# A change to a kernel

A Trainium2 kernel in raw Bass. Each change is traced through the code before it is run; then its result is given, and at the end why.

## The inputs

From the reference program:

~~~python
D_MODEL = 1024
BATCH = 1
SEQ = 512
DEPTH = 2
DEC_BATCH = 8
DEC_SEQ = 1
PAST_LEN = 2048
PAGE_SIZE = 128
N_A_LAYERS = DEPTH // 2
N_B_LAYERS = DEPTH - N_A_LAYERS
GROUP_CH = 16
N_GROUPS = D_MODEL // GROUP_CH
STATE_P = 64
DT_MIN = 0.001
DT_MAX = 0.1
N_HEADS = 16
HEAD_NOPE = 64
HEAD_ROPE = 32
HEAD_V = 64
KV_RANK = 256
Q_RANK = 384
ROPE_BASE = 10000.0
Q_BLOCK = 128
D_FF = 2816
FFN_RES = 0.5
EPS = 1e-6
NEG_BIG = -1e30
kernel_name = "yoco_s5_mla_macaron_step"
~~~

The reference program's inputs, by name, type and shape:

~~~text
x_prompt: float32 [1, 512, 1024]
x_sample: float32 [8, 1, 1024]
state_s5_re: float32 [1, 8, 64, 64]
state_s5_im: float32 [1, 8, 64, 64]
cache_ckv: float32 [160, 128, 256]
cache_kpe: float32 [160, 128, 32]
page_table: int32 [8, 16]
ffn_norm: float32 [2, 2, 1024]
ffn_w_gate: float32 [2, 2, 1024, 2816]
ffn_w_up: float32 [2, 2, 1024, 2816]
ffn_w_down: float32 [2, 2, 2816, 1024]
mix_norm: float32 [2, 1024]
s5_a_re: float32 [1, 64, 64]
s5_a_im: float32 [1, 64, 64]
s5_log_dt: float32 [1, 64]
s5_b_re: float32 [1, 64, 64, 16]
s5_b_im: float32 [1, 64, 64, 16]
s5_c_re: float32 [1, 64, 16, 64]
s5_c_im: float32 [1, 64, 16, 64]
s5_d: float32 [1, 1024]
s5_w_glu_v: float32 [1, 1024, 1024]
s5_w_glu_g: float32 [1, 1024, 1024]
mla_w_dq: float32 [1, 1024, 384]
mla_q_norm: float32 [1, 384]
mla_w_uq: float32 [1, 384, 16, 96]
mla_qn_norm: float32 [1, 64]
mla_qr_norm: float32 [1, 32]
mla_w_o: float32 [1, 1024, 1024]
kv_in_norm: float32 [1024]
kv_w_dkv: float32 [1024, 288]
kv_c_norm: float32 [256]
kv_kpe_norm: float32 [32]
kv_w_uk: float32 [256, 16, 64]
kv_w_uv: float32 [256, 16, 64]
~~~

## The kernel

This version passes the check below. Parts that the changes do not touch are left out, as marked.

~~~python
import math
from contextlib import ExitStack
import numpy as np
import concourse.bass as bass
from concourse import mybir
F32 = mybir.dt.float32
F32R = mybir.dt.float32r
I32 = mybir.dt.int32
BF16 = mybir.dt.bfloat16
ALU = mybir.AluOpType
ACT = mybir.ActivationFunctionType
AX = mybir.AxisListType
P = 128
D = 1024
KD = D // P
SEQ = 512
NB = 8
TOK = SEQ + NB
# ... lines 19 to 26 left out
NS = 64
# ... lines 28 to 33 left out
NH = 16
DN = 64
DR = 32
DQ = DN + DR
DV = 64
R = 256
RT = R // P
QR = 384
QT = QR // P
# ... lines 43 to 65 left out
S_STEPS = (3, 2, 1, 0)
T_STEPS = ((0, (0,)), (512, (1,)), (896, (2, 3)))
Q_POS = (0, 2, 1, 3)
NQT = 3 * NH // 4
Q_ORDER = [NH // 2 + g for g in range(NH // 4)] + list(range(NH // 2))
NSS = len(S_STEPS)
# ... lines 72 to 76 left out
def constants():
# ... lines 78 to 95 left out
    for h in range(4):
        c[:, C_INR + 2 * NH - 4 + h] = (q // DR == h) / DR
# ... lines 98 to 113 left out
def plan():
# ... lines 115 to 134 left out
    for _ in range(KD):
        s.add("wo", KD)
    ffn("ffn11")
    return s
class Chain:
    def __init__(self, eng, sem):
        self.eng, self.sem, self.n = eng, sem, 0
    def __call__(self, ins):
        self.n = self.n + 1
        ins.then_inc(self.sem, 1)
        self.eng.wait_ge(self.sem, self.n)
def yoco_step(nc, inp, out):
# ... lines 147 to 150 left out
    with ctx:
        def take(scope, *tensors):
            return [scope.enter_context(nc.sbuf_tensor(*t)) for t in tensors]
        def sem(name):
            return ctx.enter_context(nc.semaphore(name))
        with ExitStack() as end:
            yo, yso = take(end, ("yo", [P, 4, D], F32), ("yso", [NB, D], F32))
        with ExitStack() as s:
            ue, use = take(s, ("ue", [P, 2, L, QP, NCH], F32), ("use", [P, 2, QP, NB], F32))
        xh, xl = take(ctx, ("xh", [P, KD, TOK], F32R), ("xl", [P, KD, TOK], F32R))
        x, sq, ta, tb, cst, gain, cT, kpT, ones, epsc, sd, rstd, rstc, rbc = take(
            ctx, ("x", [P, KD, TOK], F32), ("sq", [P, 2, TOK], F32), ("ta", [P, 2, TOK], F32),
            ("tb", [P, 2, TOK], F32), ("cst", [P, C_COLS], F32), ("gain", [P, G_ROWS], F32),
            ("cT", [P, RT, TOK], F32), ("kpT", [P, TOK], F32), ("ones", [P, P], F32), ("epsc", [P, 1], F32),
            ("sd", [P, 2 * QTR], F32), ("rstd", [P, QTR], F32), ("rstc", [P, 2 * QTR], F32), ("rbc", [P, TOK], F32))
        raw = take(ctx, *[(f"raw{j}", [P, HF * P], F32) for j in range(2)])
        wh = take(ctx, *[(f"wh{j}", [P, HF * P], F32R) for j in range(2)])
        wl = take(ctx, *[(f"wl{j}", [P, HF * P], F32R) for j in range(2)])
        lpw, fcm, lst, pt = take(ctx, ("lpw", [NG, 2, L, NS], F32), ("fcm", [NG, 2, NS], F32),
                                 ("lst", [P, 2, 4, NPAIR], F32), ("pt", [1, NB * NPG], I32))
        with ExitStack() as s:
            xin, xsin, grow = take(s, ("xin", [P, 4, D], F32), ("xsin", [NB, D], F32),
                                        ("grow", [P, P], F32))
        with ExitStack() as s:
            hh, hl = take(s, ("hh", [P, NF, TOK], F32R), ("hl", [P, NF, TOK], F32R))
        with ExitStack() as s:
            u, xs, bz, cz, s0, sn, lpz, fz = take(
# ... lines 178 to 180 left out
            with ExitStack() as a:
                bnat, be, bp, wb, pr = take(
                    a, ("bnat", [P, 2, NPAIR, GC], F32), ("be", [P, 2, KD, P], F32), ("bp", [P, L, 2, NS], F32),
                    ("wb", [P, 2, L, 2, P], F32), ("pr", [P, 2, L * NS], F32))
            with ExitStack() as c:
                cp, ct, bt, kt, cpt = take(
                    c, ("cp", [P, 2, 2, L * NS], F32), ("ct", [P, 2, L + 1, 2, P], F32), ("bt", [P, 2, 2, P], F32),
                    ("kt", [P, L, P], F32), ("cpt", [P, 2, L * NS], F32))
        with ExitStack() as s:
            kpad, ckf, kpf, kw, cko, cks = take(s, ("kpad", [P, 35, TOK], F32), ("ckf", [P, RT, TOK], F32),
                                                ("kpf", [P, TOK], F32), ("kw", [P, RT + 1, TOK], F32),
                                                ("cko", [P, 4, R + DR], F32), ("cks", [NB, R + DR], F32))
        with ExitStack() as s:
            qlat, qpe, snew = take(s, ("qlat", [P, RT, NB, HP], F32), ("qpe", [P, NB, 4, HP], F32),
                                   ("snew", [NB, NB, HP], F32))
            with ExitStack() as m:
                qq, chh, chl = take(m, ("qq", [P, NQT, TOK], F32), ("chh", [P, RT, TOK], F32R),
                                    ("chl", [P, RT, TOK], F32R))
                with ExitStack() as a:
                    cqf, cqh, cql, qsq, uk, ukT = take(
# ... lines 201 to 208 stand in the diff
                uv, cb, kb, cbT, kbT, mb, nmb, lb, pb, pbT, ob, mrow, lrow, grow1, nrow, trow, own_s, own_w = take(
                    m, ("uv", [P, RT, NH * DV], F32), ("cb", [P, 2, NPG, R], F32), ("kb", [P, 2, NPG, DR], F32),
                    ("cbT", [P, RT, PAST], F32), ("kbT", [P, 4, P], F32), ("mb", [P, NB], F32), ("nmb", [P, NB], F32),
                    ("lb", [P, NB], F32), ("pb", [P, KB], F32), ("pbT", [P, NQ, P], F32), ("ob", [P, NB, R], F32),
                    ("mrow", [NB, NQ, HP], F32), ("lrow", [NB, NQ, HP], F32), ("grow1", [NB, HP], F32),
                    ("nrow", [NB, HP], F32), ("trow", [NB, HP], F32), ("own_s", [NB, HP], F32), ("own_w", [NB, NB, HP], F32))
        ps = ctx.enter_context(nc.psum_tensor("ps", [P, 8, 512], F32))
        xsm = tb[:, 0, 0:2 * NPAIR * NB].rearrange("p (r n b) -> p r n b", r=2, n=NPAIR)
        nwt, wsel = (tb[:, i, 0:NB * HP].rearrange("p (b h) -> p b h", b=NB) for i in range(2))
        def prm(j, n=1):
            src, j = (cT[0:NG].rearrange("p r t -> p (r t)"), j) if j < 16 else (kpT[0:NG, :], j - 16)
# ... lines 220 to 227 left out
        w_in = [sem("w_in0"), sem("w_in1")]
        w_hi, w_lo, w_used = sem("w_hi"), sem("w_lo"), sem("w_used")
        x_in = [sem(f"x_in{j}") for j in range(5)]
        c_in, g_in, p_in, g_zero, filled = sem("c_in"), sem("g_in"), sem("p_in"), sem("g_zero"), sem("filled")
        id_in, gf_in, x_free = sem("ident_in"), sem("ffn_gain_in"), sem("x_free")
        g_tr, g_rdy, x_tr, x_upd, sq_rdy, ss_done = (sem(n) for n in ("g_tr", "g_rdy", "x_tr", "x_upd", "sq_rdy", "ss_done"))
        std_rdy, rstd_rdy, rb_rdy = sem("std_rdy"), sem("rstd_rdy"), sem("rb_rdy")
        xn_rdy, xh_rdy, xl_rdy = sem("xn_rdy"), sem("xh_rdy"), sem("xl_rdy")
        f_sig, f_g, f_u, f_t, f_h, f_hi, f_lo, g_sig = (sem(n) for n in ("f_sig", "f_g", "f_u", "f_t", "f_h", "f_hi", "f_lo", "g_sig"))
        m_zero, d_o2, t_in, s_cz, s_ue, s_uz = sem("mla_zero"), sem("dec_o_head"), sem("trig_in"), sem("s5_ct_zero"), sem("s5_u_blocks"), sem("s5_u_zero")
        s_cpi, s_lam = sem("s5_cp_im"), sem("s5_lam_done")
        dch, ach, gch = sem("dch"), sem("ach"), sem("gch")
        pa, pd, pe_p = sem("par_act"), sem("par_dve"), sem("par_pe")
        s_in, s_tr, s_u, s_z, s_be, s_mu, s_e, s_ev, s_bb, s_bp, s_wb, s_x, s_xe = (sem("s5_" + n) for n in (
            "in", "tr", "u", "zero", "be", "mu", "lam", "lam_sb", "bb", "bp", "wb", "x", "x_sb"))
        s_sn, s_cp, s_ctp, s_ct, s_kp, s_k, s_yp, s_y1, s_y2, s_y3, s_y4 = (sem("s5_" + n) for n in (
            "sample", "cp", "ct_ps", "ct", "k_ps", "k", "y_ps", "y", "y_sq", "y_arg", "y_sig"))
        s_fp, s_fe, s_fo = sem("s5_fin_ps"), sem("s5_fin"), sem("s5_fin_out")
        k_ev, k_n, k_rot, k_rdy, k_ch, k_cl, k_op, k_oe, k_out = (sem("kv_" + n) for n in (
            "copied", "norm", "rot", "rdy", "hi", "lo", "out_ps", "out_sb", "out"))
        q_c, q_p, q_ev, q_ss, q_sd, q_rs, q_rb, q_n, q_rot, q_rdy = (sem("q_" + n) for n in (
# ... lines 249 to 256 stand in the diff
                                      "logw", "w", "w_norm", "w_ps", "lat_ps", "fin", "of", "oh", "ol"))
        y_tr, y_sb, y_out = sem("y_tr"), sem("y_sb"), sem("y_out")
        UPD = {"load": 0, "ffn00": 8, "glu": 16, "ffn01": 24, "ffn10": 32, "wo": 40, "ffn11": 48}
        SQ = {"load": 0, "ffn00": 8, "glu": 16, "ffn01": 24, "c": 32, "kp": 34, "ffn10": 35, "dq": 43, "wo": 46}
        HID = {"ffn00": 0, "ffn01": NF, "ffn10": 2 * NF, "ffn11": 3 * NF}
        NORM = {"ffn00": 1, "s5": 2, "ffn01": 3, "kv": 4, "ckv": 5, "mla": 6, "dq": 7, "ffn11": 8}
        GEN = {"ffn00": 0, "glu": 8, "ffn01": 16, "kv": 24, "ffn10": 32, "mla": 40, "ffn11": XQ + QT}
        GAIN = {"ffn00": G_FFN[0][0], "s5": G_MIX[0], "ffn01": G_FFN[0][1], "kv": G_KV, "ffn10": G_FFN[1][0],
# ... lines 265 to 267 left out
        XF = {"glu": 0, "kv": KD - 1, "wo": 2 * (KD - 1)}
        LAYER = {"ffn00": (0, 0), "ffn01": (0, 1), "ffn10": (1, 0), "ffn11": (1, 1)}
        KV = at["kv"]
        DQ0, UQ0, PR0, WO0 = at["dq"], at["uq"], at["quad"], at["wo"]
        def halves(ap):
            return ap.rearrange("p (h t) -> p h t", h=2)
        def banks(b, rows=P):
            return ps[0:rows, b:b + 2, 0:HALF]
# ... lines 276 to 283 left out
        HALVES, SPLIT = pieces([(0, HALF), (HALF, TOK)]), pieces([(0, SEQ), (SEQ, TOK)])
        def query_cols(par):
            def part(first, width, at_):
                def of_(buf, as_read=False):
                    rows = buf[par][:, 0:QT * 4 * DQ].rearrange("p (k m) -> p k m", k=QT)
                    if as_read:
                        return rows.rearrange("p k (h d) -> p k h d", d=DQ)[:, :, :, first:first + width]
                    return rows[:, :, at_:at_ + 4 * width].rearrange("p k (h d) -> p k h d", d=width)
                return of_
            def rotary(b):
                def of_(buf, as_read=False):
                    rows = buf[par][:, 0:QT * 4 * DQ].rearrange("p (k m) -> p k m", k=QT)
                    if as_read:
                        return rows.rearrange("p k (a b d) -> p k a b d", a=2, b=2)[:, :, :, b, DN:DQ]
                    return rows[:, :, 4 * DN + 2 * b * DR:4 * DN + 2 * (b + 1) * DR].rearrange("p k (a d) -> p k a d", a=2)
                return of_
            return part(0, DN, 0), rotary(0), rotary(1)
# ... lines 301 to 310 left out
        def prob(i, h, t):
            w = P * (t + 1)
            if i % 2:
                at_ = (1152, 896, 512, 0)[t]
                return pp[:, h, at_:at_ + w]
# ... lines 316 to 341 left out
        def _(sp):
            sp.dma_start(xsin[:, :], inp["x_sample"][:, 0, :]).then_inc(x_in[4], 16)
            def load_x(j):
                sp.dma_start(xin[:, :, 256 * j:256 * j + 256],
                             inp["x_prompt"][0].rearrange("(t p) d -> p t d", p=P)[:, :, 256 * j:256 * j + 256]).then_inc(x_in[j], 16)
            def load(n, par, src, nk, width=P):
                if not (isinstance(n, int) and n < 2):
                    sp.wait_ge(w_lo, n - 1)
                sp.dma_start(raw[par][:, 0:nk * width].rearrange("p (k m) -> p k m", m=width), src).then_inc(w_in[par], 16)
            def ffn(name):
# ... lines 352 to 356 left out
                def stage1(f, n):
                    load(n, par, gate[:, :, bass.ds(f * P, P)], KD)
                    load(n + 1, 1 - par, up[:, :, bass.ds(f * P, P)], KD)
                if name == "ffn00":
                    load_x(0)
                    load_x(1)
                    load(0, 0, gate[:, :, 0:P], KD)
                    load_x(2)
                    load_x(3)
                    load(1, 1, up[:, :, 0:P], KD)
                else:
                    stage1(0, b)
                with sp.Fori(1, NF) as f:
                    stage1(f, f * 2 + b)
                with sp.Fori(0, KD) as d:
                    for half in range(2):
                        load(d * 2 + (b + 2 * NF + half), (b + half) % 2, down[:, half * HF:half * HF + HF, bass.ds(d * P, P)], HF)
# ... lines 374 to 377 left out
            load(b, b % 2, gv[:, :, 0:P], KD)
            load(b + 1, (b + 1) % 2, gg[:, :, 0:P], KD)
            sp.wait_ge(x_upd, UPD["ffn00"] + KD)
            for r, nm_ in enumerate(("re", "im")):
                sp.dma_start(bnat[:, r, :, :], inp[f"s5_b_{nm_}"][0].rearrange("(n h) p c -> (h p) n c", h=2)).then_inc(s_in, 16)
                sp.dma_start(cz[:, r, :, :], inp[f"s5_c_{nm_}"][0].rearrange("(t g) c p -> (g c) t p", g=8)).then_inc(s_in, 16)
                for j in range(2):
                    sp.dma_start(s0r[:, 2 * r + j, :], inp[f"state_s5_{nm_}"][0, 4 * j:4 * j + 4].rearrange(
                        "b (n h) p -> (b n) (h p)", h=2)).then_inc(s_in, 16)
            with sp.Fori(1, KD) as d:
                load(d * 2 + b, b % 2, gv[:, :, bass.ds(d * P, P)], KD)
                load(d * 2 + (b + 1), (b + 1) % 2, gg[:, :, bass.ds(d * P, P)], KD)
            ffn("ffn01")
            dkv = inp["kv_w_dkv"].rearrange("(k p) f -> p k f", p=P)
            for j in range(RT):
                load(KV + j, (KV + j) % 2, dkv[:, :, j * P:j * P + P], KD)
            sp.wait_ge(w_lo, KV + 1)
            for j in range(4):
                sp.dma_start(raw[(KV + 2) % 2][:, 0:KD * P].rearrange("p (k r m) -> p k r m", k=KD, r=4)[:, :, j, :],
                             dkv[:, :, R:R + DR]).then_inc(w_in[(KV + 2) % 2], 16)
            ffn("ffn10")
            dq = inp["mla_w_dq"][0].rearrange("(k p) f -> p k f", p=P)
            for j in range(QT):
                load(DQ0 + j, (DQ0 + j) % 2, dq[:, :, j * P:j * P + P], KD)
            uq = inp["mla_w_uq"][0].rearrange("(k p) h d -> p k (h d)", p=P)
            for j in range(2):
                load(UQ0 + j, (UQ0 + j) % 2, uq[:, :, j * 4 * DQ:(j + 1) * 4 * DQ], QT, 4 * DQ)
            sp.wait_ge(w_used, DQ0)
            sp.dma_start(uk[:, :, :], inp["kv_w_uk"].rearrange("(t p) h d -> p t (h d)", p=P)).then_inc(l_in, 16)
            for j in range(2, NH // 4):
                load(UQ0 + j, (UQ0 + j) % 2, uq[:, :, j * 4 * DQ:(j + 1) * 4 * DQ], QT, 4 * DQ)
            ukd = inp["kv_w_uk"].rearrange("(t p) h d -> p t (h d)", p=P)
            uvd = inp["kv_w_uv"].rearrange("(t p) h d -> p t (h d)", p=P)
            def load_quad(q):
                n, par = PR0 + q, (PR0 + q) % 2
                sp.wait_ge(w_lo, n - 1)
# ... lines 414 to 421 stand in the diff
            sp.wait_ge(d_pt, 16)
            pages = page_loader(sp, d_in, 0, SP_PG)
            pages(0, 0, (a_ol, NH // 2))
            pages(1, 1)
            sp.dma_start(uv[:, :, :], uvd).then_inc(d_uv, 16)
            with sp.Fori(1, NB // 2) as i:
                for j in range(2):
                    pages(i * 2 + j, j, (d_o, i * 2 + (j - 1)))
            with sp.Fori(1, KD // 2) as i:
                for j in range(2):
                    load(i * 2 + (WO0 + j), (WO0 + j) % 2, wo[:, :, bass.ds((i * 2 + j) * P, P)], KD)
            ffn("ffn11")
            sp.wait_ge(y_sb, KD // 2)
            sp.dma_start(out[0][0].rearrange("(t p) d -> p t d", p=P)[:, :, 0:512], yo[:, :, 0:512]).then_inc(y_out, 16)
            sp.dma_start(out[1][:, 0, 0:512], yso[:, 0:512]).then_inc(y_out, 16)
            sp.wait_ge(y_sb, KD)
            sp.dma_start(out[0][0].rearrange("(t p) d -> p t d", p=P)[:, :, 512:1024], yo[:, :, 512:1024]).then_inc(y_out, 16)
            sp.dma_start(out[1][:, 0, 512:1024], yso[:, 512:1024]).then_inc(y_out, 16)
            sp.wait_ge(y_out, 64)
            sp.wait_ge(k_out, 64)
            sp.wait_ge(s_fo, 96)
        @block.scalar
        def _(act):
# ... lines 445 to 454 left out
            def hi(n, par_, width=None):
# ... lines 456 to 461 left out
                run(wh[par_][:, 0:size], raw[par_][:, 0:size], ACT.Copy).then_inc(w_hi, 1)
            def his(n, width=None):
                hi(n, n % 2, width)
            def his_q(n):
                act.wait_ge(w_in[n % 2], slots.arrived(n))
                act.wait_ge(w_used, n - 1)
                for part in query_cols(n % 2):
                    last = run(part(wh), part(raw, True), ACT.Copy)
                last.then_inc(w_hi, 1)
            def hi_loop(n0, i, step, size):
# ... lines 472 to 474 left out
                run(wh[par_][:, 0:size], raw[par_][:, 0:size], ACT.Copy).then_inc(w_hi, 1)
# ... lines 476 to 483 left out
            def high(name, k):
                g = GAIN[name]
                run(xh[:, k, :], x[:, k, :], ACT.Copy, scale=gain[:, g + k:g + k + 1]).then_inc(xh_rdy, 1)
# ... lines 487 to 492 left out
            for k in range(KD):
# ... lines 494 to 497 left out
                square(SQ["load"] + k, k % 2, x[:, k, :], (x_upd, k + 1))
            act.wait_ge(p_in, 48)
            run(prm(2)[:, 1:2], prm(2)[:, 0:1], ACT.Exp).then_inc(pa, 1)
            def ffn(name):
                b, F, U, S = at[name], HID[name], UPD[name], SQ.get(name)
                bd = b + 2 * NF
                last = {"ffn00": SQ["load"], "ffn01": SQ["glu"], "ffn11": SQ["wo"]}.get(name)
# ... lines 505 to 512 left out
                def hidden(f, j, hi2, hi3, prev=None):
# ... lines 514 to 520 left out
                    run(hh[:, bass.ds(f, 1), :].rearrange("p a t -> p (a t)"), ta[:, j, :], ACT.Copy).then_inc(f_hi, 1)
# ... lines 522 to 561 left out
            def kv_std():
                act.wait_ge(ss_done, SQ["kp"] + 1)
                run(sd[:, 0:QTR], ps[:, 4, 0:QTR], ACT.Sqrt, bias=epsc[:, 0:1], scale=1.0 / R)
                run(sd[:, QTR:2 * QTR], ps[:, 5, 0:QTR], ACT.Sqrt, bias=epsc[:, 0:1], scale=1.0 / DR).then_inc(std_rdy, 1)
            def kv_out():
# ... lines 567 to 569 left out
                run(cks[:, :], ps[0:NB, 5, 0:R + DR], ACT.Copy).then_inc(k_oe, 1)
# ... lines 571 to 573 left out
            run(s0[:, :, :, :], ps[:, 0, :].rearrange("p (r b n) -> p r n b", r=2, b=NB), ACT.Copy).then_inc(s_ev, 1)
            def chunk_inputs(t):
# ... lines 576 to 578 left out
                run(xsm[:, :, QP * t:QP * t + QP, :], x_ps[:, :, QP * NCH:QP * (NCH + NB)].rearrange("p r (q c) -> p r q c", q=QP), ACT.Copy).then_inc(s_xe, 1)
            for t in range(KD):
# ... lines 581 to 584 left out
                run(fz[:, t % 2, :], ps[:, 6, 0:2 * NS], ACT.Copy).then_inc(s_z, 1)
# ... lines 586 to 596 left out
            run(sq[0:2 * NPAIR, 1, 0:P], ps[0:2 * NPAIR, 7, 0:P], ACT.Copy).then_inc(s_fe, 1)
# ... lines 598 to 602 left out
            def powers(t):
# ... lines 604 to 607 left out
                run(lpz[:, t % 2, :, :], ps[:, 3:5, :], ACT.Copy).then_inc(s_z, 1)
            def out_matrices(t):
# ... lines 610 to 613 left out
                for h in range(2):
                    rows = slice(NS * h, NS * h + NS)
                    dst = ct[rows, t % 2].rearrange("p j r (q h c) -> p (j r) q h c", q=QP, h=2)
                    for r in range(2):
                        run(dst[:, r:2 * L + 2:2, :, h, :], src[:, r:2 * L + 2:2, :, h, :], ACT.Copy, scale=-1.0 if r else 1.0)
                    last = run(bt[rows, t % 2].rearrange("p r (q h c) -> p r q h c", q=QP, h=2)[:, :, :, h, :],
                               src[:, 2 * L + 2:2 * L + 4, :, h, :], ACT.Copy)
# ... lines 621 to 625 left out
            for t in range(KD):
# ... lines 627 to 635 left out
                run(xh[:, t, :], sq[:, t % 2, 0:TOK], ACT.Copy).then_inc(xh_rdy, 1)
# ... lines 637 to 672 left out
            for k in range(QT):
                act.wait_ge(xn_rdy, XN["dq"] + k + 1)
                run(cqh[:, k, :], ta[:, k % 2, :], ACT.Copy).then_inc(xh_rdy, 1)
            for k in range(RT):
                run(chh[:, k, :], cT[:, k, :], ACT.Copy).then_inc(k_ch, 1)
            for i in range(NQT):
# ... lines 679 to 683 left out
                if i >= 2:
                    act.wait_ge(q_ss, i - 1)
                tile = NH // 2 + g if m == 2 else 2 * g + m
                run(halves(qq[:, tile, :]), banks(2 * (i % 2)), ACT.Copy)
# ... lines 688 to 690 left out
                elif m == 2 and g + 2 == NH // 4:
                    his(PR0)
            act.wait_ge(q_ss, NQT)
            run(sd[:, 0:QTR], ps[:, 4, 0:QTR], ACT.Sqrt, bias=epsc[:, 0:1]).then_inc(q_sd, 1)
            for i in range(NH // 2):
                act.wait_ge(l_tr, i + 1)
                run(ukT[:, i, :, :], ps[:, i % 2, 0:RT * P].rearrange("p (t m) -> p t m", t=RT), ACT.Copy).then_inc(l_ev, 1)
            act.wait_ge(l_q, 1)
            act.wait_ge(m_zero, 1)
            for h in range(2):
                for r in range(RT):
                    last = run(qlat[:, r, :, h:NH:2], ps[:, 2 + h, r * NH // 2 * NB:(r + 1) * NH // 2 * NB].rearrange("p (i b) -> p b i", b=NB), ACT.Copy)
            last.then_inc(l_qe, 1)
            act.wait_ge(l_s, 1)
            run(snew[:, :, :], ps[0:NB, 3, 0:NB * HP].rearrange("p (b h) -> p b h", b=NB), ACT.Copy).then_inc(l_rdy, 1)
            run(identb[:, :], ident, ACT.Copy)
# ... lines 707 to 713 stand in the diff
                if i >= 2:
                    act.wait_ge(a_t, 6 * (i - 1))
                for h in range(2):
                    last = run(prob(i, h, t), ps[:, 2 * (n % 2) + h, 0:P * (t + 1)], ACT.Exp,
                               bias=nm[:, i % 2, t, h:h + 1], scale=SCALE, accum_out=sm[:, i % 2, t, h:h + 1])
                last.then_inc(a_e, 1)
            def probs(i, f):
                h, s = divmod(f, 3)
                c, blocks_ = T_STEPS[s]
                act.wait_ge(a_t, i * 6 + f + 1)
                if i >= 1:
                    act.wait_ge(a_o, i)
                w = sum(4 - b for b in blocks_) * P
                run(pT[:, h, c:c + w], ps[:, 4 + f % 2, 0:w], ACT.Copy).then_inc(a_te, 1)
            def weighted(i):
                act.wait_ge(a_o, i + 1)
                run(xh[:, i, 0:SEQ], ps[:, 6, :], ACT.Copy).then_inc(a_oh, 1)
# ... lines 731 to 733 left out
            for n in range(NSS):
                softmax(0, n)
            for i in range(NH // 2):
# ... lines 737 to 741 left out
                probs(i, 0)
# ... lines 743 to 746 left out
                probs(i, 2)
# ... lines 748 to 750 left out
                probs(i, 4)
                weighted(i)
            def turned(b):
                for q in range(0, 9, 2):
                    act.wait_ge(d_t, b * 9 + (q + 1))
                    if q < 8:
                        run(cbT[:, q // 4, (q % 4) * 512:(q % 4) * 512 + 512], ps[:, q % 2, :], ACT.Copy).then_inc(d_ta, 1)
                    else:
                        run(kbT[:, :, :], ps[:, 0, :].rearrange("p (g k) -> p g k", g=4), ACT.Copy).then_inc(d_ta, 1)
            turned(0)
            for b in range(NB):
# ... lines 762 to 766 left out
                run(ob[:, b, :], ps[:, 5 + b % 2, 0:R], ACT.Copy).then_inc(d_oe, 1)
# ... lines 768 to 773 left out
            run(xh[:, :, SEQ:TOK], of[:, :, :], ACT.Copy).then_inc(d_oh, 1)
            for d in range(KD):
                if d < KD - 1:
                    his(WO0 + d + 2)
                else:
                    high_freed("ffn11", "wo")
                    act.wait_ge(x_upd, UPD["wo"] + KD)
                    high("ffn11", d)
                square(SQ["wo"] + d, (SQ["wo"] + d) % 2, x[:, d, :], (x_upd, UPD["wo"] + d + 1))
            ffn("ffn11")
        @block.vector
        def _(dve):
# ... lines 786 to 818 left out
            for k in range(KD):
                dve.wait_ge(x_tr, k + 2)
                copy(x[:, k, 0:SEQ], ps[:, (2, 3, 6, 7)[k % 4], :]).then_inc(x_upd, 1)
# ... lines 822 to 929 left out
            def kv_rope():
# ... lines 931 to 935 left out
                tt(kpT[:, :], kw[:, 1, :], kw[:, 2, :], ALU.add).then_inc(k_rdy, 1)
# ... lines 937 to 939 left out
            for k in range(KD):
# ... lines 941 to 943 left out
                stt(u[:, k, SEQ:TOK], x[:, k, SEQ:TOK], g_, ps[:, 7, 0:NB], ALU.mult, ALU.mult).then_inc(s_u, 1)
# ... lines 945 to 951 left out
            def blocks(t):
                if t >= 2:
                    dve.wait_ge(s_x, t - 1)
                for q in range(QP):
                    rows = slice(32 * q, 32 * q + 32)
# ... lines 957 to 1010 left out
            for t in range(KD):
# ... lines 1012 to 1015 left out
                stt(ta[:, j, SEQ:TOK], u[:, t, SEQ:TOK], g_, ps[:, 2, NB * t:NB * t + NB], ALU.mult, ALU.add).then_inc(s_y1, 1)
# ... lines 1017 to 1028 left out
                tt(sq[:, j, SEQ:TOK], ta[:, j, SEQ:TOK], tb[:, j, SEQ:TOK], ALU.mult).then_inc(xn_rdy, 1)
# ... lines 1030 to 1088 left out
            for g in range(NH // 4):
                if g + 2 < NH // 4:
                    los_q(UQ0 + g + 2)
                elif g + 2 == NH // 4:
# ... lines 1093 to 1095 left out
            def rope(n):
                tile = Q_ORDER[n]
                dve.wait_ge(q_n, n + 1)
                if n >= 1:
                    dve.wait_ge(q_rdy, n)
                tt(ta[:, 0, :], qq[:, tile, :], cosT, ALU.mult)
                dve.wait_ge(q_rot, n + 1)
                own(tt(halves(tb[:, 0, :]), halves(sinT), banks(2 * (n % 2)), ALU.mult))
                tt(qq[:, tile, :], ta[:, 0, :], tb[:, 0, :], ALU.add).then_inc(q_rdy, 1)
            for n, tile in enumerate(Q_ORDER):
                dve.wait_ge(q_rb, n + 1)
                gq = G_QR if n < NH // 4 else G_QN
                stt(halves(qq[:, tile, :]), halves(qq[:, tile, :]), gain[:, gq:gq + 1], banks(4 + 2 * (n % 2)), ALU.mult, ALU.mult).then_inc(q_n, 1)
# ... lines 1109 to 1111 left out
            dve.wait_ge(q_rdy, NH // 4)
            for k in range(4):
                for h in range(4):
                    last = copy(qpe[DR * k:DR * k + DR, :, k, Q_POS[h]:NH:4], qq[DR * h:DR * h + DR, NH // 2:NQT, SEQ:TOK].rearrange("p g b -> p b g"))
            last.then_inc(l_pe, 1)
            def values(q, part):
                if part:
                    dve.wait_ge(w_used, PR0 + q + 1)
                else:
                    dve.wait_ge(a_v, q + 1)
                if q >= 2:
                    dve.wait_ge(a_o, 2 * q - 2)
                copy(vv[:, q % 2, 2 * part:2 * part + 2, :], ps[:, 7, :].rearrange("p (t m) -> p t m", t=2)).then_inc(a_ve, 1)
            def maximum(i, n):
                t = S_STEPS[n]
                step = i * NSS + n
                dve.wait_ge(a_s, step + 1)
                if step >= 1:
                    dve.wait_ge(a_m, step)
                own(V.tensor_reduce(mx[:, i % 2, t, :], ps[:, 2 * (n % 2):2 * (n % 2) + 2, 0:P * (t + 1)], AX.X, ALU.max))
                ts(nm[:, i % 2, t, :], mx[:, i % 2, t, :], -SCALE, None, ALU.mult).then_inc(a_m, 1)
            def normalise(i, n):
                t = S_STEPS[n]
                dve.wait_ge(a_e, i * NSS + n + 1)
                own(V.reciprocal(rs[:, i % 2, t, :], sm[:, i % 2, t, :]))
                for h in range(2):
                    p_ = prob(i, h, t)
                    last = ts(p_, p_, rs[:, i % 2, t, h:h + 1], None, ALU.mult)
                last.then_inc(a_p, 1)
            def probs(i, f):
                h, s = divmod(f, 3)
                c, blocks_ = T_STEPS[s]
                dve.wait_ge(a_t, i * 6 + f + 1)
                if i >= 1:
                    dve.wait_ge(a_o, i)
                w = sum(4 - b for b in blocks_) * P
                copy(pT[:, h, c:c + w], ps[:, 4 + f % 2, 0:w]).then_inc(a_to, 1)
# ... lines 1149 to 1152 left out
            for n in range(1, NSS):
                maximum(0, n)
                normalise(0, n - 1)
            normalise(0, NSS - 1)
            for i in range(NH // 2):
# ... lines 1158 to 1160 left out
                probs(i, 1)
                if i % 2 == 0 and more:
                    los(PR0 + i // 2 + 2)
                if more:
                    maximum(i + 1, 1)
                    normalise(i + 1, 0)
                    maximum(i + 1, 2)
                probs(i, 3)
                if more:
# ... lines 1170 to 1180 stand in the diff
                for q in range(1, 9, 2):
                    dve.wait_ge(d_t, b * 9 + (q + 1))
                    copy(cbT[:, q // 4, (q % 4) * 512:(q % 4) * 512 + 512], ps[:, q % 2, :]).then_inc(d_td, 1)
            turned(0)
            for b in range(NB):
                dve.wait_ge(d_s, b + 1)
                own(V.tensor_reduce(mb[:, b:b + 1], ps[:, 2 + b % 2, :], AX.X, ALU.max))
                ts(nmb[:, b:b + 1], mb[:, b:b + 1], -SCALE, None, ALU.mult).then_inc(d_m, 1)
                dve.wait_ge(d_pt2, b + 1)
# ... lines 1190 to 1220 left out
            for r in range(RT):
                own(tt(new, nwt[:, :, 0:NH], cT[:, r, SEQ:TOK].unsqueeze(2).to_broadcast([P, NB, NH]), ALU.mult))
# ... lines 1223 to 1232 left out
            tt(xl[:, :, SEQ:TOK], of[:, :, :], xh[:, :, SEQ:TOK], ALU.subtract).then_inc(d_ol, 1)
            for d in range(KD):
                if d < KD - 1:
                    los(WO0 + d + 2)
                else:
                    dve.wait_ge(x_upd, UPD["wo"] + d)
                    for k in range(KD - 1):
                        low("ffn11", k, GEN["ffn11"] + k)
                dve.wait_ge(w_used, WO0 + d + 1)
                tt(halves(x[:, d, :]), halves(x[:, d, :]), banks(2 * (d % 2)), ALU.add).then_inc(x_upd, 1)
            dve.wait_ge(x_upd, UPD["wo"] + KD)
# ... lines 1244 to 1246 left out
        def _(pe):
            mm = nc.tensor.matmul
            def product(n, par_, nk, srcs, bank, width=P, ready=None, first=True, last=True, free=False, each=None):
                h_, l_, k0 = srcs
                pe.wait_ge(w_lo, n + 1)
                for k in range(nk):
                    if ready is not None:
                        pe.wait_ge(ready[0], ready[1] + k + 1)
                    for m, (w, srcs_) in enumerate(((wh, (h_, l_)), (wl, (h_,)))):
                        for half in range(2):
                            for s, src in enumerate(srcs_):
                                got = mm(ps[0:width, bank + half, 0:HALF], w[par_][:, k * width:k * width + width],
# ... lines 1259 to 1266 left out
            def turn(dst, src, rows=P):
                return nc.tensor.transpose(dst, src, ident[0:rows, 0:rows])
            def sums(tick, par_, first, bank=4, rows=P, src=sq):
                pe.wait_ge(sq_rdy, tick + 1)
                for j in range(NQ):
                    got = mm(ps[HP * j:HP * j + HP, bank, 0:QTR], ones[0:rows, 0:HP], src[0:rows, par_, j * QTR:j * QTR + QTR],
                             start=first, stop=True, skip_group_check=True)
                got.then_inc(ss_done, 1)
            def spread(cuts, bank, src, off=0):
                for j, a, e, n, c in cuts:
                    got = mm(ps[:, bank + n, c:c + e - a], cst[:, C_E4 + j:C_E4 + j + 1].to_broadcast([P, P]),
                             src[:, off + a - j * QTR:off + e - j * QTR], start=True, stop=True, skip_group_check=True)
# ... lines 1279 to 1298 left out
            def ffn(name):
# ... lines 1300 to 1319 left out
                else:
# ... lines 1321 to 1325 left out
                    else:
                        pe.wait_ge(x_upd, {"ffn01": UPD["glu"], "ffn11": UPD["wo"]}[name] + KD - 1)
# ... lines 1328 to 1353 left out
                def result(d):
# ... lines 1355 to 1359 left out
                    turn(ps[0:NB, 5 + 2 * (d % 2), 0:P], x[:, d, SEQ:TOK]).then_inc(y_tr, 1)
# ... lines 1361 to 1386 left out
            def kv_turn():
# ... lines 1388 to 1395 left out
                turn(ps[0:NB, 5, R:R + DR], kpT[0:DR, SEQ:TOK], DR).then_inc(k_op, 1)
# ... lines 1397 to 1535 left out
            def query(i):
# ... lines 1537 to 1542 left out
                for k in range(QT):
                    if i == 0:
                        pe.wait_ge(xl_rdy, XQ + k + 1)
                    for o, (w, srcs) in enumerate(((wh, (cqh, cql)), (wl, (cqh,)))):
                        cols = w[n % 2][:, k * 4 * DQ + m * P:k * 4 * DQ + m * P + P]
                        for half in range(2):
                            for s, src in enumerate(srcs):
                                got = mm(ps[:, 2 * (i % 2) + half, 0:HALF], cols, src[:, k, half * HALF:half * HALF + HALF],
                                         start=k == 0 and o == 0 and s == 0, stop=k == QT - 1 and o == 1)
                got.then_inc(w_used if m == 2 else q_p, 1)
            def mean_squares(i):
# ... lines 1554 to 1556 left out
                for t in range(NQ):
                    got = mm(ps[HP * t:HP * t + HP, 4, 0:QTR], cst[:, at_:at_ + HP], qsq[:, i % 2, t * QTR:t * QTR + QTR],
                             start=i == 0, stop=i == NQT - 1, skip_group_check=True)
                got.then_inc(q_ss, 1)
            query(0)
            for i in range(NQT):
                if i + 1 < NQT:
# ... lines 1564 to 1573 left out
            def rotated(n):
                pe.wait_ge(q_n, n + 1)
                if n >= 2:
                    pe.wait_ge(q_rdy, n - 1)
                for half in range(2):
                    got = mm(ps[:, 2 * (n % 2) + half, 0:HALF], cst[:, C_ROT:C_ROT + P], qq[:, Q_ORDER[n], half * HALF:half * HALF + HALF],
# ... lines 1580 to 1582 left out
            for n, tile in enumerate(Q_ORDER):
                if n >= 2:
                    pe.wait_ge(q_n, n - 1)
                s0, w = (NH + 4 * n, DR) if n < NH // 4 else (2 * tile, DN)
                for t, a, e, half, c in HALVES:
                    for h in range(P // w):
                        pick = ident[:, HP * t + s0 + h:HP * t + s0 + h + 1].to_broadcast([P, w])
                        got = mm(ps[w * h:w * h + w, 4 + 2 * (n % 2) + half, c:c + e - a], pick, rstc[:, a - t * QTR:e - t * QTR],
                                 start=True, stop=True, skip_group_check=True)
# ... lines 1592 to 1594 left out
            pe.wait_ge(q_n, NQT)
            pe.wait_ge(q_rdy, NH // 4)
            for r in range(RT):
                for i in range(NH // 2):
                    c = (r * (NH // 2) + i) * NB
                    for h in range(2):
                        got = mm(ps[:, 2 + h, c:c + NB], ukT[DN * h:DN * h + DN, i, r, :], qq[DN * h:DN * h + DN, i, SEQ:TOK],
                                 start=True, stop=True, skip_group_check=True)
# ... lines 1603 to 1605 left out
            for r in range(RT):
                mm(ps[0:NB, 3, 0:NB * HP], cT[:, r, SEQ:TOK], qlat[:, r, :, :].rearrange("p b h -> p (b h)"), start=r == 0, stop=False)
            got = mm(ps[0:NB, 3, 0:NB * HP], kpT[0:DR, SEQ:TOK], qpe[0:DR, :, 0, :], start=False, stop=True)
            got.then_inc(l_s, 1)
            terms = ((wh, chh), (wh, chl), (wl, chh))
            def keys(i):
                q, par_ = i // 2, (PR0 + i // 2) % 2
                pe.wait_ge(w_lo, PR0 + q + 1)
                if i >= 1:
                    pe.wait_ge(a_ke, i)
                else:
                    pe.wait_ge(k_cl, RT)
                if i >= 2:
                    pe.wait_ge(a_ve, i)
                for r in range(RT):
                    for m, (w, c) in enumerate(terms):
                        at_ = 2 * r * P + (i % 2) * P
                        got = mm(ps[:, 7, :], w[par_][:, at_:at_ + P], c[:, r, 0:SEQ], start=r == 0 and m == 0, stop=r == RT - 1 and m == 2)
                got.then_inc(a_k, 1)
            def values(q, part):
                par_ = (PR0 + q) % 2
                pe.wait_ge(a_ke, 2 * q + 1 + (part if q else 1))
                if q == 0 and part == 1:
                    pe.wait_ge(a_ve, 1)
                for t in range(2):
                    rows = slice((2 * part + t) * P, (2 * part + t + 1) * P)
                    for r in range(RT):
                        for m, (w, c) in enumerate(terms):
                            at_ = (RT + r) * 2 * P
                            got = mm(ps[:, 7, t * 2 * P:(t + 1) * 2 * P], c[:, r, rows], w[par_][:, at_:at_ + 2 * P],
                                     start=r == 0 and m == 0, stop=r == RT - 1 and m == 2, skip_group_check=True)
                    if part == 1 and t == 1:
                        got.then_inc(w_used, 1)
                    elif t == 1:
                        got.then_inc(a_v, 1)
            def scores(i, n):
                t = S_STEPS[n]
# ... lines 1643 to 1661 stand in the diff
            def turned_probs(i, f):
                h, s = divmod(f, 3)
                if f == 0:
                    pe.wait_ge(a_p, (i + 1) * NSS)
                before = i * 6 + f - 2
                if before >= 0:
                    pe.wait_ge(a_to if f % 2 else a_te, before // 2 + 1)
                c = 0
                for kb_ in T_STEPS[s][1]:
                    for q in range(kb_, 4):
                        got = turn(ps[:, 4 + f % 2, c:c + P], prob(i, h, q)[:, kb_ * P:kb_ * P + P])
                        c = c + P
                got.then_inc(a_t, 1)
            def weighted(i):
                pe.wait_ge(a_te, 3 * (i + 1))
                pe.wait_ge(a_to, 3 * (i + 1))
                pe.wait_ge(a_ve, 2 * (i // 2) + 2)
                if i >= 1:
                    pe.wait_ge(a_ol, i)
                c = 0
                for kb_ in range(4):
                    for h in range(2):
                        at_ = (i % 2) * P + DV * h
                        got = mm(ps[DV * h:DV * h + DV, 6, kb_ * P:SEQ], vv[:, (i // 2) % 2, kb_, at_:at_ + DV],
                                 pT[:, h, c:c + (4 - kb_) * P], start=kb_ == 0, stop=kb_ == 3, skip_group_check=True)
                    c = c + (4 - kb_) * P
                got.then_inc(a_o, 1)
# ... lines 1689 to 1692 left out
            for n in range(NSS):
                scores(0, n)
            for i in range(NH // 2):
# ... lines 1696 to 1698 left out
                turned_probs(i, 0)
                if more:
                    scores(i + 1, 1)
                turned_probs(i, 1)
                if i + 2 < NH // 2:
                    keys(i + 2)
                if more:
                    scores(i + 1, 2)
                turned_probs(i, 2)
# ... lines 1708 to 1717 stand in the diff
                pe.wait_ge(d_in[j], (b // 2 + 1) * 2 * 16 * SP_PG)
                pe.wait_ge(d_kin[j], (b // 2 + 1) * 2 * 16 * (NPG - SP_PG))
                for q in range(9):
                    before = (5 if q % 2 == 0 else 4) * b + q // 2
                    if before:
                        pe.wait_ge(d_td if q % 2 else d_ta, before)
                    for s in range(4):
                        if q < 8:
                            src = cb[:, j, 4 * (q % 4) + s, (q // 4) * P:(q // 4) * P + P]
# ... lines 1727 to 1731 left out
            for b in range(NB):
# ... lines 1733 to 1737 left out
                for r in range(RT):
                    for c in range(NQ):
                        mm(ps[HP * c:HP * c + HP, 2 + j, :], qlat[:, r, b, :], cbT[:, r, KB * c:KB * c + KB],
                           start=r == 0, stop=False, skip_group_check=True)
                for s_ in range(4):
                    for c in range(NQ):
                        got = mm(ps[HP * c:HP * c + HP, 2 + j, s_ * P:s_ * P + P], qpe[:, b, s_, :], kbT[:, c, :],
                                 start=False, stop=True, skip_group_check=True)
# ... lines 1746 to 1755 left out
                for m in range(NQ):
                    for c in range(NQ):
                        got = mm(ps[HP * c:HP * c + HP, 5 + j, 0:R], pbT[:, m, HP * c:HP * c + HP], cb[:, j, 4 * c + m, :],
                                 start=m == 0, stop=m == NQ - 1, skip_group_check=True)
# ... lines 1760 to 1766 left out
            mm(ps[:, 3, 0:NB * HP], ones[0:NB, :], own_w[:, :, :].rearrange("p b h -> p (b h)"), start=True, stop=True)
# ... lines 1768 to 1770 left out
            for r in range(RT):
                for b in range(NB):
                    got = mm(ps[:, 5 + r, b * HP:b * HP + HP], ob[:, b, r * P:r * P + P], wsel[:, b, :],
                             start=True, stop=True, skip_group_check=True)
# ... lines 1775 to 1777 left out
            for i in range(NH // 2):
                for r in range(RT):
                    got = mm(ps[:, 0, 16 * i:16 * i + 16], uv[:, r, i * P:i * P + P], olat[:, r, :, 2 * i:2 * i + 2],
                             start=r == 0, stop=r == RT - 1, skip_group_check=True)
            got.then_inc(d_o2, 1)
            pe.wait_ge(a_ol, NH // 2)
            pe.wait_ge(d_ol, 1)
            for d in range(KD):
                if d >= 2:
                    pe.wait_ge(x_upd, UPD["wo"] + d - 1)
                product(WO0 + d, (WO0 + d) % 2, KD, X, 2 * (d % 2), free=d == KD - 1)
                if d >= 1:
                    sums(SQ["wo"] + d - 1, (SQ["wo"] + d - 1) % 2, d == 1)
            ffn("ffn11")
        @block.gpsimd
        def _(pool):
# ... lines 1794 to 1799 left out
            rows = [(0, 32, inp["ffn_norm"].rearrange("l s (k p) -> (l s k) p", p=P)),
# ... lines 1801 to 1805 left out
            for r0, n, src in rows:
                pool.dma_start(grow[r0:r0 + n, :], src).then_inc(g_in if r0 else gf_in, 16)
            for j in range(2):
                pool.dma_start(grow[G_QN:G_QN + 1, j * DN:j * DN + DN], inp["mla_qn_norm"]).then_inc(g_in, 16)
            for j in range(4):
                pool.dma_start(grow[G_QR:G_QR + 1, j * DR:j * DR + DR], inp["mla_qr_norm"]).then_inc(g_in, 16)
                pool.dma_start(grow[G_KPE:G_KPE + 1, j * DR:j * DR + DR],
# ... lines 1813 to 1844 left out
            for r in range(2):
                for h in range(2):
                    rows = slice(NS * h, NS * h + NS)
# ... lines 1848 to 1893 left out
            pool.dma_start(out[7][0].rearrange("(t p) r -> p t r", p=P), cko[:, :, R:R + DR]).then_inc(k_out, 16)
            pool.dma_start(out[8][:, 0, :], cks[:, 0:R]).then_inc(k_out, 16)
            pool.dma_start(out[9][:, 0, :], cks[:, R:R + DR]).then_inc(k_out, 16)
# ... lines 1897 to 1913 left out
def kernel(**inputs):
# ... lines 1915 to 1919 left out
    inp = {name: nc.dram_tensor(name, a.shape, mybir.dt.from_np(a.dtype), kind="ExternalInput").ap()
# ... lines 1921 to 1925 left out
~~~

## The check

Each version is built for the chip and then run in the instruction-level simulator with its race detector on. The run must end, and the outputs must be finite and agree with the reference within bounds. A version can fail by a data race, a semaphore race, a deadlock, NaN or inf, wrong values, a read of memory that it has not written, or a refusal by the build. The simulator fills memory that was never written with NaN and refuses most reads of bytes that still belong to an earlier tile.

## Change 1, to the kernel above

~~~diff
--- before.py
+++ after.py
@@ -201,8 +201,8 @@
                         a, ("cqf", [P, QT, TOK], F32), ("cqh", [P, QT, TOK], F32R), ("cql", [P, QT, TOK], F32R),
                         ("qsq", [P, 2, TOK], F32), ("uk", [P, RT, NH * DN], F32), ("ukT", [P, NH // 2, RT, P], F32))
                 with ExitStack() as a:
-                    kk, vv, pp, pT, maskb, identb, mx, nm, sm, rs = take(
-                        a, ("kk", [P, 2, SEQ], F32), ("vv", [P, 2, 4, 2 * P], F32), ("pp", [P, 2, 10 * P], F32),
+                    qs, kk, vv, pp, pT, maskb, identb, mx, nm, sm, rs = take(
+                        a, ("qs", [DQ, 4, SEQ], F32), ("kk", [DQ, 4, SEQ], F32), ("vv", [P, 2, 4, 2 * P], F32), ("pp", [P, 2, 10 * P], F32),
                         ("pT", [P, 2, 10 * P], F32), ("maskb", [P, P], BF16), ("identb", [P, P], BF16),
                         ("mx", [P, 2, 4, 2], F32), ("nm", [P, 2, 4, 2], F32), ("sm", [P, 2, 4, 2], F32), ("rs", [P, 2, 4, 2], F32))
             with ExitStack() as m:
@@ -249,8 +249,9 @@
             "down", "tile", "copied", "ss", "std", "rstd", "rb", "norm", "rot", "rdy"))
         l_in, l_tr, l_ev, l_q, l_qe, l_pe, l_s, l_rdy = (sem("lat_" + n) for n in (
             "in", "tr", "ev", "q", "q_sb", "qpe", "snew", "rdy"))
-        a_k, a_ke, a_v, a_ve, a_mk, a_s, a_m, a_e, a_p, a_t, a_te, a_to, a_o, a_oh, a_ol = (sem("att_" + n) for n in (
-            "k", "k_sb", "v", "v_sb", "mask", "s", "max", "exp", "p", "tr", "tr_a", "tr_d", "o", "oh", "ol"))
+        a_k, a_ke, a_v, a_ve, a_mk, a_s, a_m, a_e, a_p, a_t, a_te, a_to, a_o, a_oh, a_ol, a_kp = (sem("att_" + n) for n in (
+            "k", "k_sb", "v", "v_sb", "mask", "s", "max", "exp", "p", "tr", "tr_a", "tr_d", "o", "oh", "ol", "kpe"))
+        a_qs = [sem("att_qs0"), sem("att_qs1")]
         d_in, d_kin = [sem("dec_in0"), sem("dec_in1")], [sem("dec_kin0"), sem("dec_kin1")]
         d_uv, d_pt, d_t, d_ta, d_td, d_s, d_m, d_e, d_pt2, d_pe, d_o, d_oe, d_rt, d_w, d_we, d_ws, d_wp, d_l, d_fin, d_of, d_oh, d_ol = (
             sem("dec_" + n) for n in ("uv", "pt", "tr", "tr_a", "tr_d", "s", "max", "exp", "p_tr", "p_sb", "o", "o_sb", "rows",
@@ -414,8 +415,25 @@
                 for o, src in ((0, ukd), (2 * RT, uvd)):
                     sp.dma_start(raw[par][:, o * P:(o + 2 * RT) * P].rearrange("p (t m) -> p t m", t=RT),
                                  src[:, :, 2 * q * P:2 * (q + 1) * P]).then_inc(w_in[par], 16)
-            for q in range(NH // 4):
-                load_quad(q)
+            load_quad(0)
+            load_quad(1)
+            def query_rows(i):
+                for h in range(2):
+                    sp.dma_start(qs[0:DN, 2 * (i % 2) + h, :], qq[DN * h:DN * h + DN, i, 0:SEQ]).then_inc(a_qs[i % 2], 16)
+                    r0 = DN * h + DR * (i % 2)
+                    sp.dma_start(qs[DN:DQ, 2 * (i % 2) + h, :], qq[r0:r0 + DR, NH // 2 + i // 2, 0:SEQ]).then_inc(a_qs[i % 2], 16)
+            sp.wait_ge(q_ss, NQT)
+            for j in range(4):
+                sp.dma_start(kk[DN:DQ, j, :], kpT[DN:DQ, 0:SEQ]).then_inc(a_kp, 16)
+            sp.wait_ge(q_n, NQT)
+            sp.wait_ge(q_rdy, NH // 4)
+            query_rows(0)
+            query_rows(1)
+            for i in range(2, NH // 2):
+                if i % 2 == 0 and i // 2 + 1 < NH // 4:
+                    load_quad(i // 2 + 1)
+                sp.wait_ge(a_s, (i - 1) * NSS)
+                query_rows(i)
             wo = inp["mla_w_o"][0].rearrange("(k p) f -> p k f", p=P)
             for j in range(2):
                 load(WO0 + j, (WO0 + j) % 2, wo[:, :, j * P:j * P + P], KD)
@@ -707,7 +725,9 @@
             run(maskb[:, :], cst[:, C_MASK:C_MASK + P], ACT.Copy).then_inc(a_mk, 1)
             def keys(i):
                 act.wait_ge(a_k, i + 1)
-                run(kk[:, i % 2, :], ps[:, 7, :], ACT.Copy).then_inc(a_ke, 1)
+                for h in range(2):
+                    last = run(kk[0:DN, 2 * (i % 2) + h, :], ps[DN * h:DN * h + DN, 7, :], ACT.Copy)
+                last.then_inc(a_ke, 1)
             def softmax(i, n):
                 t = S_STEPS[n]
                 act.wait_ge(a_m, i * NSS + n + 1)
@@ -1170,11 +1190,11 @@
                     normalise(i + 1, 1)
                     maximum(i + 1, 3)
                     normalise(i + 1, 2)
+                probs(i, 5)
                 if i + 2 < NH // 2:
                     values(i // 2 + 1, i % 2)
                 if more:
                     normalise(i + 1, 3)
-                probs(i, 5)
                 dve.wait_ge(a_oh, i + 1)
                 tt(xl[:, i, 0:SEQ], ps[:, 6, :], xh[:, i, 0:SEQ], ALU.subtract).then_inc(a_ol, 1)
             def turned(b):
@@ -1643,19 +1663,17 @@
                 step, b = i * NSS + n, 2 * (n % 2)
                 if n == 0:
                     pe.wait_ge(a_ke, i + 1)
+                    pe.wait_ge(a_qs[i % 2], 64 * (i // 2 + 1))
                 if step == 0:
                     pe.wait_ge(a_mk, 1)
+                    pe.wait_ge(a_kp, 64)
                     pe.wait_ge(l_rdy, 1)
                 if step >= 2:
                     pe.wait_ge(a_e, step - 1)
                 for h in range(2):
-                    rows = slice(DN * h, DN * h + DN)
-                    mm(ps[:, b + h, 0:P * (t + 1)], qq[rows, i, t * P:t * P + P], kk[rows, i % 2, 0:P * (t + 1)],
+                    j = 2 * (i % 2) + h
+                    mm(ps[:, b + h, 0:P * (t + 1)], qs[:, j, t * P:t * P + P], kk[:, j, 0:P * (t + 1)],
                        start=True, stop=False, skip_group_check=True)
-                for h in range(2):
-                    r0 = DN * h + DR * (i % 2)
-                    mm(ps[:, b + h, 0:P * (t + 1)], qq[r0:r0 + DR, NH // 2 + i // 2, t * P:t * P + P], kpT[r0:r0 + DR, 0:P * (t + 1)],
-                       start=False, stop=False, skip_group_check=True)
                 for h in range(2):
                     got = mm(ps[:, b + h, P * t:P * (t + 1)], identb[:, :], maskb[:, :], start=False, stop=True, skip_group_check=True)
                 got.then_inc(a_s, 1)
@@ -1708,10 +1726,10 @@
                 if more:
                     scores(i + 1, 3)
                 turned_probs(i, 3)
+                turned_probs(i, 4)
+                turned_probs(i, 5)
                 if i + 2 < NH // 2:
                     values(i // 2 + 1, i % 2)
-                turned_probs(i, 4)
-                turned_probs(i, 5)
                 weighted(i)
             def turned(b):
                 j = b % 2
~~~

### Trace

1. The diff, in order.
 - Allocation: new `qs` [96,4,512] F32. `kk` changes from [128,2,512] to [96,4,512]. The later tensors in that scope shift up.
 - Semaphores: new `a_kp` and `a_qs[0..1]`.
 - SP: `load_quad(0)` and `load_quad(1)` first, then DMAs into `kk[DN:DQ]` and `qs`. Quads 2 and 3 are loaded inside a loop that also waits on `a_s`. The `wo` loads still come after it.
 - ACT `keys`: two 64-row copies out of bank 7.
 - DVE: `probs(i, 5)` moves before `values` and `normalise(i + 1, 3)`.
 - PE `scores`: one 96-row product per head replaces the 64-row and 32-row pair, with waits on `a_qs` and `a_kp`.
 - PE: turns 4 and 5 move before `values`.

2. Space. The new scope is 8192 (`qs`) + 8192 (`kk`) + 8192 (`vv`) + 10240 (`pp`) + 10240 (`pT`) + 256 + 256 + 4·64 = 45824 bytes. With `qq` 24960, `chh` 4160, `chl` 4160 and the 7168 of `qlat`, `qpe`, `snew`, this reaches 86272. The sibling `hh`/`hl` scope takes 2·22·520·4 = 91520 from the same base. The maximum does not grow.

3. Do the new DMA targets overwrite live bytes? `qs` covers scope bytes 0–8192, over `cqf` and part of `cqh`. `kk` covers 8192–16384, over `cqh` and `cql`. PE reads `cqh`/`cql` in `query(i)`, and `query(11)` precedes `mean_squares(11)` in PE order. `sp.wait_ge(q_ss, NQT)` stands before every one of these DMAs, so those reads have ended. `vv`, `pp` and `pT` now lie over `cql`, `qsq`, `uk` and `ukT`. They are first written after `l_q` or later PE work. The decode buffers `ob` and `own_w` now share bytes with `pT`, and some of their writers are left out. The first page load waits on `(a_ol, NH // 2)`.

4. Values and coverage. `qs[0:DN]` receives nope rows 64h..64h+63 of tile i. `qs[DN:DQ]` receives rows `DN*h + DR*(i%2)` of tile 8+i//2, the rows the removed product used. The `kpT` source is rows 64–95, one of the copies the old code used at `r0 = 64`. `kk` rows 0–63 come from ACT and rows 64–95 from the four DMAs. All 96 rows are filled for j = 0..3. `q_n >= 12` and `q_rdy >= 4` cover normalisation and rotation. A contraction of 96 starting at partition 0 fits the array.

5. Semaphore counts. Each `query_rows(i)` adds 4·16 = 64 to `a_qs[i%2]`. PE wants 64·(i//2+1): 64 for i=0, 128 for i=2, 256 for i=6. Could an increment for i=2 meet the wait for i=0? `query_rows(2)` is issued after `a_s >= 4`, so `scores(0,3)` has finished, and the wait came before it. That same wait protects the slot from being overwritten early. `a_kp` reaches 4·16 = 64.

6. ACT `keys(i)` writes slots 2·(i%2)+h. Slots are reused for i+2, whose `keys` PE places after `scores(i+1,1)`, behind all scores of i. `a_k` carries that order to ACT.

7. DVE and PE reorder. PE issues turns 3, 4, 5, then `values`, then `weighted`. DVE issues `probs(i,5)`, then `values`, matching. Turn 5 needs `a_to` for turn 3, given by `probs(i,3)` earlier. Turn 4 needs `a_te` for turn 2, from ACT `probs(i,2)`. No cycle arises between these.

8. Question: can SP's new waits starve the weight stream? SP order is now quad 0, quad 1, rows 0, rows 1, then:
 - i=2: quad 2, wait `a_s >= 4`, rows 2
 - i=3: wait 8, rows 3
 - i=4: quad 3, wait 12, rows 4
 - i=5: wait 16
 - i=6: wait 20
 - i=7: wait `a_s >= 24`, rows 7
 - only then `load(WO0 + j, ...)`.

9. DVE consumes by `if i % 2 == 0 and more: los(PR0 + i // 2 + 2)`. At i=0 it takes quad 2. SP issues that before waiting on `a_s >= 4`, so it arrives. At i=2 it takes quad 3, issued after `a_s >= 8`, which is `scores(1,3)`. PE did that in trip 0, so this passes.

10. At i=4 DVE runs `los(PR0 + 4)`. There are NH//4 = 4 quads, so this is chunk WO0. The later loop confirms it: it starts with `los(WO0 + d + 2)` at d=0, so WO0 and WO0+1 must be the chunks taken at i=4 and i=6. The body of `los` is left out, but it produces the low part of the weight that `load` puts in `raw`. It therefore needs the chunk's arrival, as `hi` does.

11. What does SP need to issue WO0? It needs `a_s >= 24`, the increment of step 23, `scores(5,3)`. PE there has `pe.wait_ge(a_e, step - 1)`, so `a_e >= 22`. That increment is ACT's `softmax(5,1)`, which waits `act.wait_ge(a_m, i * NSS + n + 1)` = 22. It comes from DVE's `maximum(5, 1)`, printed in trip i=4 as `maximum(i + 1, 1)`, after the `los` line.

12. Is there another way round? DVE is in-order and cannot pass `los(WO0)`. SP's `load(WO0)` stands after the whole loop, behind the `a_s >= 24` wait. No other printed line loads WO0. The cycle is DVE `los(WO0)` → SP load → `a_s` 24 → `a_e` 22 → `a_m` 22 → DVE. ACT's own conversion of WO0 would also stop on the missing data. In the earlier code SP issued the WO0 load gated only by `w_lo >= WO0 - 1`, which `los(PR0+2)` meets at i=0, so no such link existed.

13. Weighing. The new row copies, their counts and the 96-row products hold on the printed lines. The cycle of step 12 depends on program order and counts, so every schedule meets it, midway through prompt attention and before decode reuses the shifted buffers. The forecast is a hang in trip i=4, with SP stopped at `sp.wait_ge(a_s, 24)` and DVE waiting for the first `wo` weights.

Verdict before the run: it deadlocks (chance of passing: 3 in 100).

### Result

The version deadlocked.

~~~text
DeadlockException: Deadlock detected!
simulate(): machine quiescent with 41 timeline(s) still parked — deadlock:
  core 0 I-11752: parked on SemWait { wait: SyncWait { sync_type: semaphore, id: 213, ant_name: Some("att_exp"), wait_mode: sem_ge_imm, wait_value: Some(21), wait_reg: None }, receive_overhead_ns: 29 }
  core 0 I-16047: parked on SemWait { wait: SyncWait { sync_type: semaphore, id: 220, ant_name: Some("att_ol"), wait_mode: sem_ge_imm, wait_value: Some(8), wait_reg: None }, receive_overhead_ns: 8 }
  core 0 I-2493: parked on SemWait { wait: SyncWait { sync_type: semaphore, id: 100, ant_name: Some("w_in0"), wait_mode: sem_ge_im
~~~

## Trying a fix

Steps 11 and 12 found this cycle. The cut message parks waits on att_exp 21, att_ol 8 and w_in0. The 21 fits scores(5,2) or normalise(5,0), so ACT likely stopped on WO0 before softmax(5,0), one step earlier than step 11 says. WO0 must therefore load ahead of SP's last a_s wait.

~~~diff
--- before.py
+++ after.py
@@ -430,12 +430,13 @@
             query_rows(0)
             query_rows(1)
+            wo = inp["mla_w_o"][0].rearrange("(k p) f -> p k f", p=P)
             for i in range(2, NH // 2):
                 if i % 2 == 0 and i // 2 + 1 < NH // 4:
                     load_quad(i // 2 + 1)
+                elif i % 2 == 0:
+                    load(WO0, WO0 % 2, wo[:, :, 0:P], KD)
                 sp.wait_ge(a_s, (i - 1) * NSS)
                 query_rows(i)
-            wo = inp["mla_w_o"][0].rearrange("(k p) f -> p k f", p=P)
-            for j in range(2):
-                load(WO0 + j, (WO0 + j) % 2, wo[:, :, j * P:j * P + P], KD)
+            load(WO0 + 1, (WO0 + 1) % 2, wo[:, :, P:2 * P], KD)
             sp.wait_ge(d_pt, 16)
             pages = page_loader(sp, d_in, 0, SP_PG)
~~~

WO0 is now issued at i=6, behind only a_s >= 16 and w_lo >= WO0 - 1, both met before trip 4. WO0+1 follows a_s >= 24, which trip 4 reaches, and trip 6 is its first consumer. Chunk order and arrival counts stay the same. The remaining risk is a fault that the hang hid: own_w now shares bytes with pT and maskb, and some of its writers are left out. That lowers the odds moderately. Chance of passing: 80 in 100.

The patched version passed the check.

The run confirms that the `WO0` load breaks the cycle; the patched version was not run on a chip. It cures the fault and keeps the whole change. `WO0` still follows `a_s >= 16`, and `WO0 + 1` follows 24. The forecast's "behind only" is too narrow: `q_ss`, `q_n` and `q_rdy` also stand ahead in SP's queue. ACT's stop and its first use of `WO0 + 1` were guesses at left-out lines.

## Why change 1 failed

The rule comes from the code: on in-order queues, a load must not stand behind a wait for progress that comes only after the load's own consumer. Before the change the two first `wo` loads stood behind no `a_s` wait, and DVE reached the `w_lo` counts that they wait for before it needed the chunks. A chip would hang too, as an unsatisfiable set of semaphore waits; not run.

The trace in hindsight. Steps 8 to 12 decided it, by setting SP's wait for `a_s` 24 against DVE's `los(WO0)` at i = 4. The space sum (45824, 86272, 91520), the 64 per `query_rows` and `w_lo >= WO0 - 1` at i = 0 recount correctly. Step 10 rested on the left-out body of `los`; the parked `w_in0` agrees with it, though the cut message names neither the engine nor the count, and the passing run bears out that the late `WO0` load closed the cycle. The patched version keeps the new copies, the 96-row products and the reordered turns, so those doubts close for the simulator. Step 3's left-out decode writers raised no error there.

To carry over. When compute-progress waits are put into a DMA queue that also feeds a weight stream, list every load behind each new wait. Check that the progress that is waited for does not depend, directly or through other engines, on a consumer getting past such a load, including chunks of the next phase fetched ahead.
